# A change to a kernel

A Trainium2 kernel in raw Bass. Each change is traced through the code before it is run; then its result is given, and at the end why.

## The inputs

From the reference program:

~~~python
D_MODEL = 1024
BATCH = 1
SEQ = 1024
DEPTH = 1
A_GROUPS = 4
A_GROUP_CH = 128
A_CHUNK = 128
A_WIDTH = A_GROUPS * A_GROUP_CH
B_HEADS = 4
B_HEAD_DIM = 128
B_CONV = 4
B_CHUNK = 64
B_WIDTH = B_HEADS * B_HEAD_DIM
C_PATTERNS = ((128, 1), (512, 4), (2048, 16))
C_GROUPS = 3
C_HEADS = 4
C_HEAD_DIM = 128
C_BLOCK = 128
C_WIDTH = C_HEADS * C_HEAD_DIM
C_QK_W = C_GROUPS * C_WIDTH
REL_BUCKETS = 32
REL_MAX_DIST = 2048
N_BRANCH = 3
BRANCH_W = 512
N_IN = 2 * A_WIDTH + 4 * B_WIDTH + 2 * B_HEADS + 2 * C_QK_W + C_WIDTH + N_BRANCH * D_MODEL
MOE_GROUPS = 4
MOE_EXPERTS_PER_GROUP = 8
MOE_EXPERTS = MOE_GROUPS * MOE_EXPERTS_PER_GROUP
MOE_TOPK = 2
MOE_FF = 512
MOE_BLOCK = 128
EPS = 1e-6
kernel_name = 'hybrid_gated_parallel_mixers_hier_moe'
~~~

The reference program's inputs, by name, type and shape:

~~~text
x: float32 [1, 1024, 1024]
norm_mix_g: float32 [1, 1024]
w_in: float32 [1, 1024, 9736]
a_ln_g: float32 [1, 512]
a_ln_b: float32 [1, 512]
a_w_s: float32 [1, 4, 128, 128]
a_b_s: float32 [1, 4, 128]
b_conv_w: float32 [1, 4, 1536]
b_a_log: float32 [1, 4]
b_dt_bias: float32 [1, 4]
b_norm_g: float32 [1, 128]
rel_bias: float32 [32, 12]
w_branch: float32 [1, 3, 512, 1024]
w_out: float32 [1, 1024, 1024]
norm_ffn_g: float32 [1, 1024]
w_group: float32 [1, 1024, 4]
w_expert: float32 [1, 1024, 32]
w1: float32 [1, 32, 1024, 512]
w3: float32 [1, 32, 1024, 512]
w2: float32 [1, 32, 512, 1024]
final_norm_g: float32 [1024]
~~~

## The kernel

This version passes the check below. Parts that the changes do not touch are left out, as marked.

~~~python
import math
from contextlib import ExitStack
import numpy as np
import concourse.bass as bass
from concourse import mybir
F32 = mybir.dt.float32
F32R = mybir.dt.float32r
I32 = mybir.dt.int32
ALU = mybir.AluOpType
ACT = mybir.ActivationFunctionType
AX = mybir.AxisListType.X
P = 128
T = 1024
D = 1024
NT = T // P
KD = D // P
EPS = 1e-6
HALF = 512
# ... lines 19 to 22 left out
X_GROUPS = ((0, 1), (1, 2), (2, 4), (4, 8))
# ... lines 24 to 46 left out
HD = 128
# ... lines 48 to 59 left out
NX = 32
# ... lines 61 to 65 left out
class Region:
    def __init__(self, nc, base):
        self.nc, self.at = nc, base
    def __call__(self, name, shape, dt=F32):
        size = 4 * int(np.prod(shape[1:]))
        t = self.nc.alloc_sbuf_tensor_at(name, list(shape), dt, offset=self.at)
        self.at += (size + 31) // 32 * 32
        return t
# ... lines 74 to 80 left out
    at = 0
    for (window, dil), cols in zip(PATTERNS, BAND_COLS):
# ... lines 83 to 99 left out
    def link(self, ins):
        ins.then_inc(self.sem, 1)
        self.n += 1
        self.eng.wait_ge(self.sem, self.n if self.i is None else self.i * self.per + self.n)
def build(nc, x, w_in_t, w_first, g_mix, a_ws_t, a_bs, a_gb, sel, relb, conv_w, b_hv, b_ng, b_masks, w_br, w_o, g_ffn, w_r, iotas, tok_ids, w_e, g_fin, out):
    ctx = ExitStack()
    with ctx:
# ... lines 107 to 114 left out
        ss = const("ss", [P, NT])
        rs = const("rs", [P, NT])
        ba = const("ba", [P, NT, 8])
        rs_t = const("rs_t", [P, NT])
# ... lines 119 to 145 left out
        END_CONST = const.at
        low = Region(nc, END_CONST)
# ... lines 148 to 165 left out
        psum = ctx.enter_context(nc.psum_tensor("psum", [P, 8 * HALF], F32))
        ps = [psum[:, b * HALF:(b + 1) * HALF] for b in range(8)]
# ... lines 168 to 172 left out
        nd = nc.dram_tensor("attention_scratch", [NH, T, 3 * (HD + 2)], F32).ap()
# ... lines 174 to 237 left out
        s_ss = sem("sums_of_squares")
        s_ms = sem("mean_squares")
        s_rt = sem("roots")
# ... lines 241 to 285 left out
        S = rb("S", [P, NH, P])
# ... lines 287 to 344 left out
        def banks4(b):
            return ps[b].rearrange("p (h n) -> p h n", h=NH)
# ... lines 347 to 379 left out
        XB_AT = rx2.at
# ... lines 381 to 415 left out
        ohb_over = Region(nc, DTMP_AT)("r_ohb_over", [P, 2 * NT, N_OVER])
        goh = rr("r_goh", [P, NT, 4])
        cand = Region(nc, rr.at)("r_cand", [P, NT, 8])
        selt = rr("r_selt", [P, 3, 4, 8])
        oh = rr("r_oh", [P, 2, NT, 8])
        assert rr.at <= TEMP_AT + 4 * (6 * NH * P + 3 * T + 2 * HALF), rr.at
# ... lines 422 to 444 left out
        s_cnt = sem("expert_counts")
# ... lines 446 to 449 left out
        FF = HD * NH
        rm = Region(nc, LATE)
# ... lines 452 to 458 left out
        e_raw = rm("e_raw", [P, 6, 4 * FF])
        e_h = rm("e_h", [P, 6, 4 * FF], F32R)
        e_l = rm("e_l", [P, 6, 4 * FF], F32R)
        xT_h = rm("xT_h", [P, KD, P], F32R)
        xT_l = rm("xT_l", [P, KD, P], F32R)
        sg = rm("sg", [P, FF])
        assert rm.at <= XB_AT, (rm.at, XB_AT)
        rm2 = Region(nc, XB_AT)
        xb = rm2("xb", [P, D])
        hid = rm2("hid", [P, FF])
        hT2_h = rm2("hT2_h", [P, 4, P], F32R)
        hT2_l = rm2("hT2_l", [P, 4, P], F32R)
        yb = rm2("yb", [P, D])
        rq = Region(nc, E_AT + 4 * (2 * 6 + 4) * 4 * FF)
        ohp_over = rq("r_ohp_over", [P, 2 * NT, P])
        rq2 = Region(nc, E_AT + 4 * (6 + 4) * 4 * FF)
        opad = rq2("r_opad", [P, NX], I32)
        opadf = rq2("r_opadf", [P, NX])
        opre = rq2("r_opre", [P, 2, NX // 2 + NX])
# ... lines 478 to 482 left out
        print("RM2", rm2.at, XB_AT, rm.at, X2_AT)
        assert rm2.at <= TEMP_AT + 4 * (6 * NH * P + 3 * T + 2 * HALF) + 4 * D and rq2.at <= E_AT + 4 * 2 * 6 * 4 * FF
        h2s = nc.dram_tensor("h2_scratch", [2 * T, D], F32).ap()
        ybs = nc.dram_tensor("expert_rows", [2 * T, D], F32).ap()
        s_er = [sem(f"expert_weights_loaded{c}") for c in range(6)]
        s_eh13, s_eh2 = sem("up_weights_high"), sem("down_weights_high")
        s_el13, s_el2 = sem("up_weights_low"), sem("down_weights_low")
        s_e13 = sem("up_chunks_used")
# ... lines 491 to 497 left out
        s_xl = sem("rows_low")
        s_si = sem("silu")
        s_hd = sem("hidden")
        s_th = sem("hidden_transposed")
        s_hh2 = sem("hidden_high")
        s_hl2 = sem("hidden_low")
        s_ye = sem("expert_rows_out")
        s_ys = sem("expert_rows_stored")
        rf = Region(nc, E_AT)
        yg = rf("yg", [P, NT, 2, D])
        diag = rf("diag", [P, NT, 2, P])
        fjunk = rf("fjunk", [P, D])
        assert rf.at <= E_AT + 4 * 10 * 4 * FF
# ... lines 511 to 517 stand in the diff
        s_fx = sem("final_gain_loaded")
        s_f3 = sem("x3_made")
        s_fo = sem("output_made")
        s_out = sem("output_stored")
        block = ctx.enter_context(nc.Block())
        def mm3(out_ap, lh, ll, rh, rl, first, last):
            nc.tensor.matmul(out_ap, ll, rh, start=first, stop=False)
            nc.tensor.matmul(out_ap, lh, rl, start=False, stop=False)
            return nc.tensor.matmul(out_ap, lh, rh, start=False, stop=last)
# ... lines 527 to 536 left out
        def _(sp):
# ... lines 538 to 636 left out
            def load_chunk(b, e, c):
                src = w_e[bass.ds(e, 1), c].rearrange("a s p f -> p (a s) f")
                sp.dma_start(e_raw[:, c].rearrange("p (s f) -> p s f", s=2), src).then_inc(s_er[c], 16)
            def load_expert(b, e, chunks):
                for c in chunks:
                    sp.wait_ge(*((s_el13, b * 4 + (c - 3)) if c < 4 else (s_el2, b * 2 + (c - 5))))
# ... lines 643 to 661 left out
            sp.dma_start(gfin[:], g_fin).then_inc(s_fx, 16)
# ... lines 663 to 666 left out
            for t in FINAL:
                sp.wait_ge(s_fo, FINAL.index(t) + 1)
                sp.dma_start(out[t * P:(t + 1) * P, :], x3[:, t]).then_inc(s_out, 16)
            sp.wait_ge(s_out, 16 * NT)
        @block.gpsimd
        def _(pool):
# ... lines 673 to 699 left out
            def table(h):
# ... lines 701 to 703 left out
                for g in range(3):
                    n, end = BAND_COLS[g], BAND_ALL - BAND_AT[g]
                    for first, cols, rows_ in ((0, slice(0, n), P),) if g < 2 else ((0, slice(HD // 2, HD), HD // 2), (HD // 2, slice(0, HD // 2), HD // 2)):
                        pool.dma_start(c_tab[first:first + rows_, end - n + cols.start:end - n + cols.stop],
                                       bass.AP(tensor=frs.tensor, offset=(4 * g + h) * BIAS_LEN + at + first + cols.start,
                                               ap=[[1, rows_], [1, cols.stop - cols.start]])).then_inc(s_ctab, 16)
# ... lines 710 to 720 left out
            def rows_stored(j):
# ... lines 722 to 724 left out
                one, four, sixteen = (nd[h, :, g * (HD + 2):(g + 1) * (HD + 2)] for g in range(3))
                pool.dma_start(one[t * P:(t + 1) * P], row[:, 0]).then_inc(done, 16)
# ... lines 727 to 800 left out
            def store(b, first=False):
# ... lines 802 to 805 left out
                pool.wait_ge(s_ye, b * 2 + 2)
# ... lines 807 to 824 left out
            with pool.Fori(NX, NX + N_OVER) as b:
                with pool.If(b < nb):
# ... lines 827 to 830 left out
                    pool.wait_ge(s_ye, b * 2 + 2)
# ... lines 832 to 838 left out
        def _(act):
            junk = psum[:, 6 * HALF:8 * HALF]
            def x_squares(t):
# ... lines 842 to 844 left out
                nc.scalar.activation(junk, xs[:, t], ACT.Square, accum_out=ss[:, t:t + 1]).then_inc(s_ss0, 1)
            def x_root(n):
                act.wait_ge(s_ms0, n + 1)
                tiles = slice(*X_GROUPS[n])
                nc.scalar.activation(rs[:, tiles], ss[:, tiles], ACT.Sqrt).then_inc(s_rt0, 1)
            def w_high(c):
# ... lines 851 to 853 left out
                nc.scalar.copy(chunk_cols(w_h[:, c % 2], c), chunk_cols(wraw, c)).then_inc(s_wh, 1)
            def h_high(t):
                for q in range(2):
                    n = 2 * t + q
                    act.wait_ge(s_xt, n + 1)
                    nc.scalar.copy(hT_h[:, 4 * q:4 * q + 4, t * P:(t + 1) * P], banks4(2 + n % 4)).then_inc(s_hh, 1)
            def evacuate(n):
# ... lines 861 to 864 left out
                if c == 0:
                    nc.scalar.copy(cv[:, g, CW:2 * CW], bank[:, 0:CW])
                    nc.scalar.copy(ba[:, g], bank[:, CW:CWX]).then_inc(s_ev, 1)
                elif c < CH_VA:
                    nc.scalar.copy(cv[:, 2 * g:2 * g + 2, 0:CW], two).then_inc(s_ev, 1)
                elif c < CH_U:
                    for a in range(2):
                        t = 2 * g + a
                        ins = nc.scalar.activation(av[:, t, (c - CH_VA) * CW:(c - CH_VA + 1) * CW], two[:, a], ACT.Gelu_apprx_tanh,
                                                   accum_out=a_sum2[:, c - CH_VA, t:t + 1])
# ... lines 875 to 878 left out
                else:
# ... lines 880 to 889 left out
                    elif CH_QK <= c < CH_Z and (c - CH_QK) % 3:
                        d = 4 ** ((c - CH_QK) % 3)
                        o = stage[:, r % RING].rearrange("p (r b q) -> p b r q", r=d, b=2)[:, g % 2]
                        nc.scalar.copy(o, bank.rearrange("p (q r) -> p r q", r=d)).then_inc(s_ev, 1)
                    else:
                        nc.scalar.copy(o, bank).then_inc(s_ev, 1)
            def v_squares(t):
# ... lines 897 to 899 left out
                nc.scalar.activation(ps[6], av[:, t], ACT.Square, bias=a_sum[:, t:t + 1], accum_out=a_sq[:, t:t + 1]).then_inc(s_asq, 1)
            def conv_silu(n):
                act.wait_ge(s_bconv, n + 1)
                nc.scalar.activation(co[:, n % 2], co[:, n % 2], ACT.Silu).then_inc(s_bsilu, 1)
                if n < NQ:
# ... lines 905 to 907 left out
                    nc.scalar.activation(b_sq[:, n % 2], co[:, n % 2], ACT.Square).then_inc(s_bsq, 1)
# ... lines 909 to 924 left out
            def probs_out(j):
# ... lines 926 to 929 left out
                nc.scalar.copy(c_pt[:, j % 2, 0:n], psum[:, 4 * HALF:4 * HALF + n]).then_inc(s_pt2, 1)
# ... lines 931 to 938 left out
            def rows_out(j):
                act.wait_ge(s_pv, j + 1)
                nc.scalar.copy(c_row[:, j % 3, :, 0:HD], ps[6][:, 0:3 * HD].rearrange("p (g n) -> p g n", g=3)).then_inc(s_yc, 1)
# ... lines 942 to 944 left out
            def rows_turned(h, r):
# ... lines 946 to 948 left out
                nc.scalar.copy(c_yt[:, r * HALF:(r + 1) * HALF], ps[7]).then_inc(s_yo, 1)
# ... lines 950 to 976 left out
            for n in range(FIRST_GROUPS, N_SLOT):
# ... lines 978 to 993 left out
                if n == A_SQ_SLOT + NT:
                    act.wait_ge(s_avs, 1)
                    nc.scalar.activation(a_sq[:], a_sq[:], ACT.Sqrt).then_inc(s_art, 1)
# ... lines 997 to 1019 left out
            def r_out(i, l, u):
                act.wait_ge(s_tr, 12 * i + 2 * (l - 1) + u + 1)
                nc.scalar.copy(Ri[:, (2 * i + u) % 4], banks4(2 + u)).then_inc(s_r, 1)
            def vn_out(t):
                act.wait_ge(s_v, t + 1)
                nc.scalar.copy(vn[:, t % 2], banks4(7)).then_inc(s_vn, 1)
            def o_out(t):
# ... lines 1027 to 1029 left out
                nc.scalar.copy(o_sb[:, t % 4], banks4(7)).then_inc(s_oe, 1)
# ... lines 1031 to 1033 left out
                nc.scalar.activation(o_sq[:, t % 2], o_sb[:, t % 4], ACT.Square, scale=float(HD) ** -0.5).then_inc(s_oq, 1)
# ... lines 1035 to 1045 left out
            def y_high(br, k):
                act.wait_ge(s_yl, 16 * (br + 1))
                nc.scalar.copy(y_h[br % 2][:, k], y_raw[br % 2][:, k]).then_inc(s_yh, 1)
            def branch_high(m):
                act.wait_ge(s_br[m % 3], 16 * (m // 3 + 1))
                nc.scalar.copy(br_h[:, m % 3], br_raw[:, m % 3]).then_inc(s_bh, 1)
# ... lines 1052 to 1054 left out
            def wo_high(k):
                act.wait_ge(s_wor, 16 * (k + 1))
                nc.scalar.copy(wo_h[:, k], wo_raw[:, k]).then_inc(s_woh, 1)
            def m_high(k):
                for h in range(2):
                    tok = slice(h * HALF, (h + 1) * HALF)
                    act.wait_ge(s_mg, 2 * (2 * NB + k) + h + 1)
                    nc.scalar.copy(m_h[:, k, tok], merged[:, k, tok]).then_inc(s_mh, 1)
            def h2_out(t):
                for q in range(2):
# ... lines 1065 to 1067 left out
                    nc.scalar.copy(h2T[:, t % 2, 4 * q:4 * q + 4], banks4(q)).then_inc(s_h2, 1)
# ... lines 1069 to 1105 left out
            for m in range(3 * NB):
# ... lines 1107 to 1113 left out
                if m in WO_AT:
                    wo_high(WO_AT.index(m))
                if br == 2:
                    m_high(k)
            for t in range(NT):
# ... lines 1119 to 1123 left out
                nc.scalar.activation(junk2[:], x2[:, t], ACT.Square, accum_out=ss[:, t:t + 1]).then_inc(s_q2, 1)
                act.wait_ge(s_m2, t + 1)
                nc.scalar.activation(rs[:, t:t + 1], ss[:, t:t + 1], ACT.Sqrt).then_inc(s_r2, 1)
            h2_out(NT - 1)
            def high(b, c, peeled):
                act.wait_ge(s_er[c], b * 16 + 16)
                if not peeled:
                    if c < 4:
                        act.wait_ge(s_e13, b * 4 + (c - 3))
                    else:
                        act.wait_ge(s_e2, b * 2 + (c - 5))
                nc.scalar.copy(e_h[:, c], e_raw[:, c]).then_inc(s_eh13 if c < 4 else s_eh2, 1)
            def rows_high(b):
                for r in range(2):
                    act.wait_ge(s_tx, b * 2 + (r + 1))
                    nc.scalar.copy(xT_h[:, 4 * r:4 * r + 4], banks4(r)).then_inc(s_xh, 1)
            def silu(b):
                act.wait_ge(s_e13, b * 4 + 2)
                if not (isinstance(b, int) and b == 0):
                    act.wait_ge(s_hd, b)
                nc.scalar.activation(sg[:], ps[2], ACT.Silu).then_inc(s_si, 1)
            def hidden_high(b):
                act.wait_ge(s_th, b + 1)
                nc.scalar.copy(hT2_h[:], banks4(6)).then_inc(s_hh2, 1)
            def rows_out(b, first):
                if not first:
                    act.wait_ge(s_ys, b * 16)
                for r in range(2):
                    act.wait_ge(s_e2, b * 2 + 2)
                    nc.scalar.copy(yb[:, r * HALF:(r + 1) * HALF], ps[4 + r]).then_inc(s_ye, 1)
# ... lines 1154 to 1172 stand in the diff
                silu(b)
                rows_high(b + 1)
                high(b + 1, 3, False)
                rows_out(b - 1, first)
                hidden_high(b)
                for c in range(4, 6):
                    high(b, c, False)
# ... lines 1180 to 1189 stand in the diff
            act.wait_ge(s_rd1, OVER_READ)
            nb = act.value_load(bexp[0:1, N_OVER:N_OVER + 1], min_val=NX, max_val=NX + N_OVER)
            with act.Fori(NX, NX + N_OVER) as b:
                with act.If(b < nb):
                    act.wait_ge(s_e2, b * 2)
                    for c in range(4):
                        high(b, c, False)
                    rows_high(b)
                    silu(b)
                    hidden_high(b)
                    for c in range(4, 6):
# ... lines 1201 to 1221 stand in the diff
            cd = Chain(dve, s_cd)
            def x_mean(n):
                four = slice(*X_GROUPS[n])
                dve.wait_ge(s_ss0, X_GROUPS[n][1])
                nv.tensor_scalar(ss[:, four], ss[:, four], 1.0 / D, EPS, ALU.mult, ALU.add).then_inc(s_ms0, 1)
                dve.wait_ge(s_rt0, n + 1)
                cd.link(nv.reciprocal(rs[:, four], rs[:, four]))
                cd.link(nv.scalar_tensor_tensor(rs_t[:, four], ss[:, four], -0.5, rs[:, four], ALU.mult, ALU.mult))
                cd.link(nv.tensor_tensor(rs_t[:, four], rs_t[:, four], rs[:, four], ALU.mult))
                nv.scalar_tensor_tensor(rs[:, four], rs_t[:, four], 1.5, rs[:, four], ALU.add, ALU.mult).then_inc(s_rs0, 1)
                dve.wait_ge(s_rs0, n + 1)
            def x_normalized(t):
                dve.wait_ge(s_grow, 16)
                nv.scalar_tensor_tensor(xs[:, t], xs[:, t], rs[:, t:t + 1], grow[:], ALU.mult, ALU.mult).then_inc(s_xn, 1)
            def h_low(t):
                for q in range(2):
                    n = 2 * t + q
                    o = (slice(None), slice(4 * q, 4 * q + 4), slice(t * P, (t + 1) * P))
                    dve.wait_ge(s_hh, n + 1)
                    nv.tensor_tensor(hT_l[o], banks4(2 + n % 4), hT_h[o].bitcast(F32), ALU.subtract).then_inc(s_hl, 1)
            def w_low(c):
                dve.wait_ge(s_wh, c + 1)
                nv.tensor_tensor(chunk_cols(w_l[:, c % 2], c), chunk_cols(wraw, c), chunk_cols(w_h[:, c % 2], c).bitcast(F32), ALU.subtract).then_inc(s_wl, 1)
            def bias_out():
                for b in range(2):
                    w = min(HALF, BIAS_LEN - b * HALF)
                    dve.wait_ge(s_frmm, b + 1)
                    nv.tensor_copy(c_fr[:, b * HALF:b * HALF + w], ps[2 + b][0:12, 0:w]).then_inc(s_fr, 1)
# ... lines 1250 to 1254 left out
            def v_roots():
                dve.wait_ge(s_asq, NT)
                nv.tensor_scalar(a_sq[:], a_sq[:], 1.0 / NC, EPS, ALU.mult, ALU.add).then_inc(s_avs, 1)
                dve.wait_ge(s_art, 1)
                cd.link(nv.reciprocal(a_sq[:], a_sq[:]))
# ... lines 1260 to 1265 left out
            def y_gated(n):
                o = a_u[:, n % NH, (n // NH) * HALF:(n // NH + 1) * HALF]
                dve.wait_ge(s_asv, n + 1)
                dve.wait_ge(s_ev, groups_done(CH_B - 1))
                sv, g = banks4(2 + n % 4), n % NH
# ... lines 1271 to 1290 left out
            def small_math(part):
                if part == 0:
# ... lines 1293 to 1297 left out
                    nv.tensor_scalar(qs[:], ps[7][:, 0:NT * NQ].rearrange("p (t n) -> p t n", n=NQ), EPS, None, ALU.add).then_inc(s_bm, 1)
# ... lines 1299 to 1312 left out
                elif part == 3:
# ... lines 1314 to 1316 left out
                    nv.tensor_tensor(gall[:, 1], gall[:, 1], gall[:, 0], ALU.subtract).then_inc(s_bm, 1)
# ... lines 1318 to 1355 left out
            def group_maxima(h):
                dve.wait_ge(s_cr, 16 * (h + 1))
                cd.link(nv.reduce_max(c_mx[:], c_all[:, :, :, HD], AX))
                nv.tensor_tensor(c_w[:], c_all[:, :, :, HD], c_mx[:].to_broadcast([P, NT, 3]), ALU.subtract).then_inc(s_cm, 1)
# ... lines 1360 to 1440 left out
            def decayed(t, a):
                b = 6 if t == 1 else 4
                dve.wait_ge(s_kk, 2 * t + 1 + a)
                if a == 0:
                    dve.wait_ge(s_de, t + 1)
                    nv.tensor_tensor(AT[:, t % 6], decay[:, t % 2], banks4(b), ALU.mult).then_inc(s_al, 1)
                else:
                    nv.tensor_tensor(LT[:, t % 4], decay[:, t % 2], banks4(b + 1), ALU.mult).then_inc(s_al, 1)
# ... lines 1449 to 1453 left out
            def masked(i, l, u):
                dve.wait_ge(s_pp, 12 * i + 2 * (l - 1) + u + 1)
                nv.tensor_tensor(Pm[:, u], banks4(u), bheads(b_lev[:, 1 + l]), ALU.mult).then_inc(s_p, 1)
            def corrected(i, l, u):
                dve.wait_ge(s_x, 12 * i + 2 * (l - 1) + u + 1)
                o = Di[:, (2 * i + u) % 4] if l < LEVELS - 1 else Ri[:, (2 * i + u) % 4]
                nv.tensor_tensor(o, o, banks4(u), ALU.subtract).then_inc(s_d, 1)
# ... lines 1461 to 1471 left out
            def o_norm(t, part):
                y, o = o_y[:, t % 4], o_t[:, t % 2]
                if part == 1:
# ... lines 1475 to 1478 left out
                    nv.scalar_tensor_tensor(o, banks4(b), EPS, y, ALU.add, ALU.mult).then_inc(s_n1, 1)
# ... lines 1480 to 1491 left out
            def y_low(br, k):
                u = br % 2
                dve.wait_ge(s_yh, NH * br + k + 1)
                nv.tensor_tensor(y_l[u][:, k], y_raw[u][:, k], y_h[u][:, k].bitcast(F32), ALU.subtract).then_inc(s_yl2, 1)
            def branch_low(m):
                u = m % 3
                dve.wait_ge(s_bh, m + 1)
                nv.tensor_tensor(br_l[:, u], br_raw[:, u], br_h[:, u].bitcast(F32), ALU.subtract).then_inc(s_bl, 1)
# ... lines 1500 to 1510 left out
            def wo_low(k):
                dve.wait_ge(s_woh, k + 1)
                nv.tensor_tensor(wo_l[:, k], wo_raw[:, k], wo_h[:, k].bitcast(F32), ALU.subtract).then_inc(s_wol, 1)
            def m_low(k):
                for h in range(2):
                    tok = slice(h * HALF, (h + 1) * HALF)
                    dve.wait_ge(s_mh, 2 * k + h + 1)
                    nv.tensor_tensor(m_l[:, k, tok], merged[:, k, tok], m_h[:, k, tok].bitcast(F32), ALU.subtract).then_inc(s_ml, 1)
            nv.memset(S[:], 0.0).then_inc(s_su, 1)
            nv.memset(eps_col[:], EPS).then_inc(s_eps, 1)
# ... lines 1521 to 1630 left out
            def row_tile(t):
                one = slice(t, t + 1)
# ... lines 1633 to 1638 left out
                nv.tensor_scalar(ss[:, one], ss[:, one], 1.0 / D, EPS, ALU.mult, ALU.add).then_inc(s_m2, 1)
# ... lines 1640 to 1648 left out
                nv.scalar_tensor_tensor(xn2[:, t % 2], x2[:, t], rs[:, one], gffn[:], ALU.mult, ALU.mult).then_inc(s_xn2, 1)
# ... lines 1650 to 1662 left out
            def route(n):
                t0, t1 = ROUTE_GROUPS[n]
                S, g = slice(t0, t1), t1 - t0
# ... lines 1666 to 1690 left out
            def placed(n):
                t0, t1 = ROUTE_GROUPS[n]
                S, g = slice(t0, t1), t1 - t0
# ... lines 1694 to 1700 left out
                for_pairs = dsum[:, :, S].rearrange("p a (t n) -> p a t n", n=1).to_broadcast([P, 2, g, P])
                r.link(nv.tensor_tensor(o[:, 0:2 * g].rearrange("p (a t) n -> p a t n", a=2), for_pairs,
                                        iotp[:].rearrange("p (a t n) -> p a t n", a=1, t=1).to_broadcast([P, 2, g, P]), ALU.is_equal))
                assert r.n == PLACED[n], r.n
# ... lines 1705 to 1716 stand in the diff
                Z = NX // 2
                r.link(nv.tensor_copy(opre[:, 0, Z:], opadf[:]))
                for a in range(5):
                    src, dst, d = opre[:, a % 2], opre[:, 1 - a % 2], 1 << a
                    r.link(nv.tensor_tensor(dst[:, Z:], src[:, Z:], src[:, Z - d:Z + NX - d], ALU.add))
                ends = opre[:, 1, Z:]
                r.link(nv.tensor_tensor(opadf[:], ends, opadf[:], ALU.subtract))
                r.link(nv.tensor_tensor(otmp[:], O[:], opadf[:].rearrange("p (a t n) -> p a t n", a=1, t=1).to_broadcast([P, 2, NT, NX]), ALU.mult))
# ... lines 1725 to 1768 left out
            def low(b, c):
                dve.wait_ge(*((s_eh13, b * 4 + (c + 1)) if c < 4 else (s_eh2, b * 2 + (c - 3))))
                nv.tensor_tensor(e_l[:, c], e_raw[:, c], e_h[:, c].bitcast(F32),
                                 ALU.subtract).then_inc(s_el13 if c < 4 else s_el2, 1)
            def rows_low(b):
                for r_ in range(2):
                    dve.wait_ge(s_xh, b * 2 + (r_ + 1))
                    nv.tensor_tensor(xT_l[:, 4 * r_:4 * r_ + 4], banks4(r_), xT_h[:, 4 * r_:4 * r_ + 4].bitcast(F32),
                                     ALU.subtract).then_inc(s_xl, 1)
            def hidden(b):
                dve.wait_ge(s_si, b + 1)
                dve.wait_ge(s_e13, b * 4 + 4)
                if not (isinstance(b, int) and b == 0):
                    dve.wait_ge(s_th, b)
                nv.tensor_tensor(hid[:], sg[:], ps[3], ALU.mult).then_inc(s_hd, 1)
            def hidden_low(b):
# ... lines 1785 to 1803 stand in the diff
            def down_low(b):
                for c in range(4, 6):
                    low(b, c)
            def dve_block(b):
                next_low(b)
                hidden(b)
# ... lines 1810 to 1818 stand in the diff
            assert r.n == OVER_READ, r.n
# ... lines 1820 to 1828 stand in the diff
            cd.link(nv.tensor_scalar(m1[:], md[:], 1.0, None, ALU.add))
            cd.link(nv.reciprocal(m1[:], m1[:]))
            cd.link(nv.tensor_tensor(gates2[:, :, 0:1], gp[:], m1[:], ALU.mult))
            cd.link(nv.tensor_tensor(gates2[:, :, 1:2], gates2[:, :, 0:1], md[:], ALU.mult))
            nb = dve.value_load(bexp[0:1, N_OVER:N_OVER + 1], min_val=NX, max_val=NX + N_OVER)
            with dve.Fori(NX, NX + N_OVER) as b:
                with dve.If(b < nb):
                    for c in range(4):
                        low(b, c)
                    rows_low(b)
                    hidden(b)
                    hidden_low(b)
                    down_low(b)
            for t in SUMMED:
                for a in range(2):
                    ins = nv.tensor_scalar(diag[:, t, a], ident[:], gates2[:, t, a:a + 1], None, ALU.mult)
                ins.then_inc(s_dg, 1)
# ... lines 1846 to 1877 stand in the diff
            pe.wait_ge(s_cst, 3)
            def x_transposed(t):
                pe.wait_ge(s_xn, t + 1)
# ... lines 1881 to 1888 left out
            def first_chunk(t):
# ... lines 1890 to 1894 left out
                wh, wl, tile = chunk_cols(w_h[:, 0], 0), chunk_cols(w_l[:, 0], 0), slice(t * P, (t + 1) * P)
                for k in range(KD):
                    ins = mm3(ps[t % 2][:, 0:CWX], hT_h[:, k, tile], hT_l[:, k, tile], wh[:, k], wl[:, k], k == 0, k == KD - 1)
                ins.then_inc(s_grp, 1)
            def half_group(n, half):
# ... lines 1900 to 1905 left out
                if c < CH_U:
                    t = 2 * g + half
                    tile = slice(t * P, (t + 1) * P)
                    for k in range(KD):
                        ins = mm3(ps[n % 2][:, half * CW:(half + 1) * CW], hT_h[:, k, tile], hT_l[:, k, tile], wh[:, k], wl[:, k],
                                  k == 0, k == KD - 1)
                else:
                    a, tok = slice((g // 2) * P, (g // 2 + 1) * P), slice((g % 2) * HALF, (g % 2 + 1) * HALF)
                    for k in range(4 * half, 4 * half + 4):
                        ins = mm3(ps[n % 2], wh[:, k, a], wl[:, k, a], hT_h[:, k, tok], hT_l[:, k, tok], k == 0, k == KD - 1)
                if half == 1:
                    ins.then_inc(s_grp, 1)
            def bias_products():
# ... lines 1919 to 1921 left out
                for b in range(2):
                    w = min(HALF, BIAS_LEN - b * HALF)
                    mm(ps[2 + b][0:12, 0:w], c_relb[:], c_sel[:, b * HALF:b * HALF + w], start=True, stop=True).then_inc(s_frmm, 1)
# ... lines 1925 to 2185 left out
            def out_half(t, r):
                tile, cols = slice(t * P, (t + 1) * P), slice(r * HALF, (r + 1) * HALF)
# ... lines 2188 to 2238 left out
            def counts():
# ... lines 2240 to 2242 left out
                mm(o, ones[:], Osum[:, NT - 1], start=False, stop=True).then_inc(s_cnt, 1)
            def overflow_table():
                pe.wait_ge(s_rd1, OVER_PLACED)
                for n in range(2 * NT):
                    ins = mm(ps[7][:, 0:N_OVER], ohp_over[:, n], ohb_over[:, n], start=n == 0, stop=n == 2 * NT - 1)
                ins.then_inc(s_ovt, 1)
# ... lines 2249 to 2268 left out
            def up(b):
                pe.wait_ge(s_xl, b * 2 + 2)
                for c in range(4):
                    pe.wait_ge(s_el13, b * 4 + (c + 1))
                    if c % 2 == 0 and not (isinstance(b, int) and b == 0):
                        pe.wait_ge((s_si, s_hd)[c // 2], b)
                    for kk in range(4):
                        k, cols = 4 * (c % 2) + kk, slice(kk * FF, (kk + 1) * FF)
                        ins = mm3(ps[2 + c // 2], xT_h[:, k], xT_l[:, k], e_h[:, c, cols], e_l[:, c, cols], k == 0, k == KD - 1)
                    ins.then_inc(s_e13, 1)
            def rows_transposed(b, peeled):
                pe.wait_ge(s_xb, b * 16 + 16)
                for r in range(2):
                    if not peeled:
                        pe.wait_ge(s_xl, b * 2 + (r - 1))
                    for j in range(4):
# ... lines 2285 to 2295 stand in the diff
                        for r in range(2):
                            cols = slice(kk * D + r * HALF, kk * D + (r + 1) * HALF)
                            ins = mm3(ps[4 + r], hT2_h[:, k], hT2_l[:, k], e_h[:, at + c - 4, cols], e_l[:, at + c - 4, cols], k == 0, k == 3)
                    ins.then_inc(s_e2, 1)
            def hidden_transposed(b):
                pe.wait_ge(s_hd, b + 1)
                if not (isinstance(b, int) and b == 0):
                    pe.wait_ge(s_hl2, b)
                for k in range(4):
                    ins = nc.tensor.transpose(banks4(6)[:, k], hid[:, k * P:(k + 1) * P], ident[:])
                ins.then_inc(s_th, 1)
# ... lines 2307 to 2315 stand in the diff
            hidden_transposed(1)
            with pe.Fori(2, NX - 1) as b:
                up(b)
                rows_transposed(b + 1, False)
# ... lines 2320 to 2327 stand in the diff
            with pe.Fori(NX, NX + N_OVER) as b:
                with pe.If(b < nb):
                    rows_transposed(b, False)
                    up(b)
                    hidden_transposed(b)
                    down(b)
# ... lines 2334 to 2341 stand in the diff
def delta_masks():
    a, b = np.arange(P)[:, None], np.arange(P)[None, :]
    masks = [1.0 * (a <= b), np.where(a <= b, 0.0, NEG)]
    for l in range(LEVELS):
# ... lines 2346 to 2350 left out
    at = [6152, 512, 768, 0, 256] + list(range(1024, 2560, CW))
# ... lines 2352 to 2359 left out
def layout_experts(w1, w3, w2):
    out = np.empty((w1.shape[0], 6, 2, P, D), np.float32)
    for at, w in ((0, w1), (2, w3)):
        out[:, at:at + 2] = w.reshape(-1, 2, 2, 2, P, NC).transpose(0, 1, 2, 4, 3, 5).reshape(-1, 2, 2, P, D)
    out[:, 4:6] = w2.reshape(-1, 2, 2, P, D)
# ... lines 2365 to 2372 left out
def kernel(**inputs):
# ... lines 2374 to 2379 left out
    rows = dict(
# ... lines 2381 to 2383 left out
        g_mix=lay(np.broadcast_to(a["norm_mix_g"][0], (P, D))),
# ... lines 2385 to 2393 left out
        w_br=lay(a["w_branch"][0].reshape(3, NH, P, D // P, P).transpose(0, 3, 2, 1, 4)),
        w_o=lay(a["w_out"][0].reshape(KD, P, D)),
        g_ffn=lay(np.broadcast_to(a["norm_ffn_g"][0], (P, D))),
# ... lines 2397 to 2408 left out
~~~

## The check

Each version is built for the chip and then run in the instruction-level simulator with its race detector on. The run must end, and the outputs must be finite and agree with the reference within bounds. A version can fail by a data race, a semaphore race, a deadlock, NaN or inf, wrong values, a read of memory that it has not written, or a refusal by the build. The simulator fills memory that was never written with NaN and refuses most reads of bytes that still belong to an earlier tile.

## Change 1, to the kernel above

~~~diff
--- before.py
+++ after.py
@@ -511,7 +511,8 @@
         x3 = x2
         gfin = Region(nc, X2_AT - 4 * D)("gfin", [P, D])
         assert rm2.at <= X2_AT - 4 * D
-        FINAL, SUMMED = (1, 0, 3, 2, 5, 4, 6, 7), (0, 2, 4)
+        FINAL, SUMMED = (1, 0, 2, 3, 4, 5, 6, 7), (0, 2, 3, 4, 5, 6)
+        FINAL_GROUPS = ((0, 1), (1, 3), (3, 5), (5, 7), (7, 8))
         s_fg = [sem(f"rows_returned{t}") for t in range(NT)]
         s_dg = sem("gate_diagonals_made")
         s_fp = sem("rows_summed")
@@ -1154,19 +1155,19 @@
             for c in range(4):
                 high(0, c, True)
             rows_high(0)
-            for c in range(3):
+            high(1, 0, False)
+            silu(0)
+            for c in range(1, 3):
                 high(1, c, False)
-            silu(0)
             rows_high(1)
             high(1, 3, False)
             hidden_high(0)
             for c in range(4, 6):
                 high(0, c, True)
-            def last_high(b):
-                for c in range(4, 6):
-                    act.wait_ge(s_er[c], b * 16 + 16)
-                    act.wait_ge(s_e13, b * 4 + (c - 3))
-                    nc.scalar.copy(e_h[:, c - 4], e_raw[:, c]).then_inc(s_eh2, 1)
+            def last_high(b, c):
+                act.wait_ge(s_er[c], b * 16 + 16)
+                act.wait_ge(s_e13, b * 4 + (c - 3))
+                nc.scalar.copy(e_h[:, c - 4], e_raw[:, c]).then_inc(s_eh2, 1)
             def act_block(b, first):
                 for c in range(3):
                     high(b + 1, c, False)
@@ -1180,10 +1181,11 @@
             act_block(1, True)
             with act.Fori(2, NX - 1) as b:
                 act_block(b, False)
-            last_high(NX - 1)
             silu(NX - 1)
+            last_high(NX - 1, 4)
+            hidden_high(NX - 1)
+            last_high(NX - 1, 5)
             rows_out(NX - 2, False)
-            hidden_high(NX - 1)
             nc.scalar.activation(gd[:], gd[:], ACT.Exp).then_inc(s_gx, 1)
             nc.scalar.activation(md[:], md[:], ACT.Exp).then_inc(s_gx, 1)
             rows_out(NX - 1, False)
@@ -1201,21 +1203,22 @@
                         high(b, c, False)
                     rows_out(b, False)
             def x3_squares(n):
-                t = FINAL[n]
                 act.wait_ge(s_f3, n + 1)
                 if n:
                     act.wait_ge(s_ss, n)
-                nc.scalar.activation(fjunk[:], x3[:, t], ACT.Square, accum_out=ss[:, t:t + 1]).then_inc(s_ss, 1)
-            def x3_root(n):
-                t = FINAL[n]
-                act.wait_ge(s_ms, n + 1)
-                nc.scalar.activation(rs[:, t:t + 1], ss[:, t:t + 1], ACT.Sqrt).then_inc(s_rt, 1)
+                nc.scalar.activation(fjunk[:], x3[:, FINAL[n]], ACT.Square, accum_out=ss[:, n:n + 1]).then_inc(s_ss, 1)
+            def x3_root(i):
+                tiles = slice(*FINAL_GROUPS[i])
+                act.wait_ge(s_ms, i + 1)
+                nc.scalar.activation(rs[:, tiles], ss[:, tiles], ACT.Sqrt).then_inc(s_rt, 1)
             nc.scalar.activation(rs_t[:, 0:1], ones[:, 0:1], ACT.Sqrt).then_inc(s_rt, 1)
-            for n in range(NT):
-                x3_squares(n)
-                if n:
-                    x3_root(n - 1)
-            x3_root(NT - 1)
+            for i, (n0, n1) in enumerate(FINAL_GROUPS):
+                x3_squares(n0)
+                if i:
+                    x3_root(i - 1)
+                for n in range(n0 + 1, n1):
+                    x3_squares(n)
+            x3_root(len(FINAL_GROUPS) - 1)
         @block.vector
         def _(dve):
             nv = nc.vector
@@ -1705,12 +1708,13 @@
             def rows_of(at, n, table, z):
                 r.link(nv.tensor_scalar(z, table, 0.0, float(NO_ROW), ALU.is_equal, ALU.mult))
                 r.link(nv.scalar_tensor_tensor(ridx[:, at:at + n], z, -1.0, table, ALU.add, ALU.add))
+            def counts_read():
+                dve.wait_ge(s_cnt, 1)
+                r.link(nv.tensor_scalar(opadf[:], ps[3][:, NT * NX:(NT + 1) * NX], 1.0, -1.0, ALU.max, ALU.add))
             def overflow_places():
                 r.link(nv.memset(opre[:], 0.0))
                 r.link(nv.tensor_tensor(gd[:], lg[:, :, 0:4], gm[:].to_broadcast([P, NT, 4]), ALU.subtract))
                 r.link(nv.tensor_tensor(md[:], m2[:], m1[:], ALU.subtract))
-                dve.wait_ge(s_cnt, 1)
-                r.link(nv.tensor_scalar(opadf[:], ps[3][:, NT * NX:(NT + 1) * NX], 1.0, -1.0, ALU.max, ALU.add))
                 r.link(nv.tensor_copy(opad[:], opadf[:]))
                 r.link(nv.tensor_scalar(opad[:], opad[:], -P, None, ALU.bitwise_and))
                 r.link(nv.tensor_copy(opadf[:], opad[:]))
@@ -1785,19 +1789,18 @@
                 dve.wait_ge(s_hh2, b + 1)
                 nv.tensor_tensor(hT2_l[:], banks4(6), hT2_h[:].bitcast(F32), ALU.subtract).then_inc(s_hl2, 1)
             low(0, 0)
+            counts_read()
+            for c in range(1, 4):
+                low(0, c)
             rows_low(0)
-            low(0, 1)
             overflow_places()
-            low(0, 2)
-            low(0, 3)
             overflow()
             def next_low(b):
                 for c in range(3):
                     low(b + 1, c)
-            def last_low(b):
-                for c in range(4, 6):
-                    dve.wait_ge(s_eh2, b * 2 + (c - 3))
-                    nv.tensor_tensor(e_l[:, c - 4], e_raw[:, c], e_h[:, c - 4].bitcast(F32), ALU.subtract).then_inc(s_el2, 1)
+            def last_low(b, c):
+                dve.wait_ge(s_eh2, b * 2 + (c - 3))
+                nv.tensor_tensor(e_l[:, c - 4], e_raw[:, c], e_h[:, c - 4].bitcast(F32), ALU.subtract).then_inc(s_el2, 1)
             def next_rows_low(b):
                 rows_low(b + 1)
                 low(b + 1, 3)
@@ -1810,9 +1813,10 @@
                 next_rows_low(b)
                 hidden_low(b)
                 down_low(b)
+            hidden(0)
+            rows_low(1)
             next_low(0)
-            hidden(0)
-            next_rows_low(0)
+            low(1, 3)
             hidden_low(0)
             dve.wait_ge(s_ovt, 1)
             rows_of(NX, N_OVER, ps[7][:, 0:N_OVER], otab[:])
@@ -1820,9 +1824,10 @@
             down_low(0)
             with dve.Fori(1, NX - 1) as b:
                 dve_block(b)
-            last_low(NX - 1)
             hidden(NX - 1)
+            last_low(NX - 1, 4)
             hidden_low(NX - 1)
+            last_low(NX - 1, 5)
             dve.wait_ge(s_gx, 2)
             cd.link(nv.reduce_sum(gp[:], gd[:], AX))
             cd.link(nv.reciprocal(gp[:], gp[:]))
@@ -1846,32 +1851,38 @@
             def x3_made(n):
                 t = FINAL[n]
                 if t in SUMMED:
-                    dve.wait_ge(s_fp, SUMMED.index(t) + 1)
-                    nv.tensor_tensor(x3[:, t], x3[:, t], psum[:, SUMMED.index(t) * D:(SUMMED.index(t) + 1) * D], ALU.add).then_inc(s_f3, 1)
+                    k = SUMMED.index(t)
+                    dve.wait_ge(s_fp, k + 1)
+                    nv.tensor_tensor(x3[:, t], x3[:, t], psum[:, k % 4 * D:(k % 4 + 1) * D], ALU.add).then_inc(s_f3, 1)
                 else:
                     dve.wait_ge(s_fg[t], 32)
                     cd.link(nv.scalar_tensor_tensor(x3[:, t], yg[:, t, 0], gates2[:, t, 0:1], x3[:, t], ALU.mult, ALU.add))
                     nv.scalar_tensor_tensor(x3[:, t], yg[:, t, 1], gates2[:, t, 1:2], x3[:, t], ALU.mult, ALU.add).then_inc(s_f3, 1)
-            def x3_mean(n):
-                one = slice(FINAL[n], FINAL[n] + 1)
-                dve.wait_ge(s_ss, n + 1)
-                nv.tensor_scalar(ss[:, one], ss[:, one], 1.0 / D, EPS, ALU.mult, ALU.add).then_inc(s_ms, 1)
-            def x3_scaled(n):
-                t, one = FINAL[n], slice(FINAL[n], FINAL[n] + 1)
-                dve.wait_ge(s_rt, n + 2)
-                cd.link(nv.reciprocal(rs[:, one], rs[:, one]))
-                cd.link(nv.scalar_tensor_tensor(rs_t[:, one], ss[:, one], -0.5, rs[:, one], ALU.mult, ALU.mult))
-                cd.link(nv.tensor_tensor(rs_t[:, one], rs_t[:, one], rs[:, one], ALU.mult))
-                cd.link(nv.scalar_tensor_tensor(rs[:, one], rs_t[:, one], 1.5, rs[:, one], ALU.add, ALU.mult))
-                nv.scalar_tensor_tensor(x3[:, t], x3[:, t], rs[:, one], gfin[:], ALU.mult, ALU.mult).then_inc(s_fo, 1)
+            def x3_mean(i):
+                tiles = slice(*FINAL_GROUPS[i])
+                dve.wait_ge(s_ss, FINAL_GROUPS[i][1])
+                nv.tensor_scalar(ss[:, tiles], ss[:, tiles], 1.0 / D, EPS, ALU.mult, ALU.add).then_inc(s_ms, 1)
+            def x3_scaled(i):
+                tiles = slice(*FINAL_GROUPS[i])
+                dve.wait_ge(s_rt, i + 2)
+                cd.link(nv.reciprocal(rs[:, tiles], rs[:, tiles]))
+                cd.link(nv.scalar_tensor_tensor(rs_t[:, tiles], ss[:, tiles], -0.5, rs[:, tiles], ALU.mult, ALU.mult))
+                cd.link(nv.tensor_tensor(rs_t[:, tiles], rs_t[:, tiles], rs[:, tiles], ALU.mult))
+                cd.link(nv.scalar_tensor_tensor(rs[:, tiles], rs_t[:, tiles], 1.5, rs[:, tiles], ALU.add, ALU.mult))
+                for n in range(*FINAL_GROUPS[i]):
+                    t = FINAL[n]
+                    nv.scalar_tensor_tensor(x3[:, t], x3[:, t], rs[:, n:n + 1], gfin[:], ALU.mult, ALU.mult).then_inc(s_fo, 1)
             dve.wait_ge(s_fx, 16)
-            for n in range(NT + 2):
-                if n < NT:
+            for i, (n0, n1) in enumerate(FINAL_GROUPS):
+                x3_made(n0)
+                if i:
+                    x3_mean(i - 1)
+                for n in range(n0 + 1, n1):
                     x3_made(n)
-                if 1 <= n <= NT:
-                    x3_mean(n - 1)
-                if 2 <= n:
-                    x3_scaled(n - 2)
+                if i:
+                    x3_scaled(i - 1)
+            x3_mean(len(FINAL_GROUPS) - 1)
+            x3_scaled(len(FINAL_GROUPS) - 1)
         @block.tensor
         def _(pe):
             mm = nc.tensor.matmul
@@ -2285,11 +2296,12 @@
                         k = 4 * r + j
                         ins = nc.tensor.transpose(ps[r][:, j * P:(j + 1) * P], xb[:, k * P:(k + 1) * P], ident[:])
                     ins.then_inc(s_tx, 1)
-            def down(b, at=4):
-                pe.wait_ge(s_hl2, b + 1)
-                if not (isinstance(b, int) and b == 0):
-                    pe.wait_ge(s_ye, b * 2)
-                for c in range(4, 6):
+            def down(b, at=4, parts=(4, 5)):
+                if parts[0] == 4:
+                    pe.wait_ge(s_hl2, b + 1)
+                    if not (isinstance(b, int) and b == 0):
+                        pe.wait_ge(s_ye, b * 2)
+                for c in parts:
                     pe.wait_ge(s_el2, b * 2 + (c - 3))
                     for kk in range(2):
                         k = 2 * (c - 4) + kk
@@ -2307,9 +2319,9 @@
             rows_transposed(0, True)
             unused_products(1, 4)
             up(0)
-            overflow_table()
             rows_transposed(1, False)
             hidden_transposed(0)
+            overflow_table()
             up(1)
             rows_transposed(2, False)
             down(0)
@@ -2320,8 +2332,9 @@
                 down(b - 1)
                 hidden_transposed(b)
             up(NX - 1)
-            down(NX - 2)
+            down(NX - 2, parts=(4,))
             hidden_transposed(NX - 1)
+            down(NX - 2, parts=(5,))
             down(NX - 1, at=0)
             pe.wait_ge(s_rd1, OVER_READ)
             nb = pe.value_load(bexp[0:1, N_OVER:N_OVER + 1], min_val=NX, max_val=NX + N_OVER)
@@ -2334,8 +2347,10 @@
             for n, t in enumerate(SUMMED):
                 pe.wait_ge(s_dg, n + 1)
                 pe.wait_ge(s_fg[t], 32)
+                if n >= 4:
+                    pe.wait_ge(s_f3, FINAL.index(SUMMED[n - 4]) + 1)
                 for r in range(2):
-                    b, cols = 2 * n + r, slice(r * HALF, (r + 1) * HALF)
+                    b, cols = 2 * (n % 4) + r, slice(r * HALF, (r + 1) * HALF)
                     mm(ps[b], diag[:, t, 0], yg[:, t, 0, cols], start=True, stop=False)
                     ins = mm(ps[b], diag[:, t, 1], yg[:, t, 1, cols], start=False, stop=True)
                 ins.then_inc(s_fp, 1)
~~~

### Trace

1. Hunks, in order.
- FINAL, SUMMED and FINAL_GROUPS: six tiles go through the PE instead of three, and the root math is grouped.
- ACT head: `high(1, 0)`, then `silu(0)`, then the other chunks. `last_high` is split per chunk.
- ACT tail: `silu(31)`, `last_high(31,4)`, `hidden_high(31)`, `last_high(31,5)`, `rows_out(30)`.
- ACT final: `ss` and `rs` columns are indexed by n; s_ms and s_rt count groups.
- DVE: `counts_read` (s_cnt, ps[3], `opadf`) moves ahead of `low(0,1..3)`. `rows_low(0)` follows the lows. `hidden(0)` and `rows_low(1)` come before `next_low(0)`.
- DVE tail: `hidden(31)`, `last_low(4)`, `hidden_low(31)`, `last_low(5)`.
- DVE final: grouped means and scalings, with psum slot `k % 4`.
- PE: `down` gains `parts`. `overflow_table` goes after `hidden_transposed(0)`. The tail is up(31), down(30) part 4, hidden_transposed(31), down(30) part 5, down(31). The summed rows reuse bank pairs behind an s_f3 wait.

2. Head, counts. Can `up(0)` overwrite ps[3] before `counts_read`? `up(0)` at c = 2 waits `s_el13` >= 3. `low(0,2)` is issued on DVE after the `r.link` wait of `counts_read`, so the read is complete. The number of links in `r` is the same as before (one moved), so an OVER_PLACED threshold past both positions keeps its meaning. `opadf` lies from chunk 10 of the expert area, that is in `e_h[:, 4:6]` if E_AT is the base of `e_raw`. The line that sets E_AT is left out. `high(0,4)` on ACT follows `hidden_high(0)`, which needs s_th >= 1, then s_hd >= 1, then `hidden(0)`, issued after `overflow()`. That write is held back. Earlier users of the `opadf` bytes are in lines left out.

3. Head, cycle search.
- PE `up(0)` needs s_xl 2 and s_el13 1..4; all come from DVE before `overflow_places`.
- `rows_transposed(1)` needs s_xl 1 and 2.
- `hidden_transposed(0)` needs s_hd 1. `hidden(0)` needs s_si 1 and s_e13 4. ACT `silu(0)` comes after `high(1,0)`, which needs s_e13 >= 1 and the load of chunk 0; that load is released by `low(0,0)`.
- `overflow_table` needs s_rd1, raised before `hidden(0)`.
- `rows_low(1)` needs s_xh 4. ACT `rows_high(1)` follows `high(1,2)` (s_e13 >= 3) and needs s_tx 4 from `rows_transposed(1)`.
- DVE waits s_ovt only after `hidden_low(0)`, and PE issues the table right after s_th = 1.

No cycle shows in the printed lines. The table's operand `ohp_over` sits in the e_l chunk 4 area, and `down_low(0)` comes after the s_ovt wait.

4. Tail, the weights. `last_high(31,4)` writes `e_h[:,0]` after s_e13 >= 31*4+1 = 125, the count when `up(31)` has finished c = 0. Chunk 5 waits 126, so `e_h[:,1]` is free. The s_eh2 count is 62 after block 30, then 63 and 64; `last_low` waits 63 and 64. `e_l[:,0]` is covered through the same s_e13. On the PE, `down(31, at=0)` waits s_el2 63 and 64. The weights hold.

5. Tail, deadlock. `hidden(31)` needs s_si 32, s_e13 128 and s_th 31. ACT `silu(31)` needs s_e13 126 and s_hd 31. `down(30, parts=(4,))` needs s_hl2 31, s_ye 60 and s_el2 61; the ACT and DVE blocks with b = 30 raise all of them. `hidden_transposed(31)` needs s_hd 32. `rows_out(30)` needs s_e2 62, from part 5. All of this moves forward.

6. Tail, the hidden operand. Who still reads `hT2_h` when `hidden_high(31)` writes it? `hT2_h` is `[P, 4, P]` with one buffer. The PE order is now:
`down(NX - 2, parts=(4,))`
`hidden_transposed(NX - 1)`
`down(NX - 2, parts=(5,))`
Part 5 has c = 5, k = 2*(5-4)+kk = 2 and 3, and issues `mm3(ps[4 + r], hT2_h[:, k], hT2_l[:, k], ...)` for block 30. So `hT2_h[:,2:4]` of block 30 is read after the transposes of block 31.
The writer is `act.wait_ge(s_th, b + 1)` with b = 31, that is s_th >= 32, then `nc.scalar.copy(hT2_h[:], banks4(6))`. s_th reaches 32 at the last transpose, before the part-5 matmuls. PE program order puts those matmuls behind the increment, not ahead of it.

7. Does an earlier ACT wait cover it? Before `hidden_high(31)` ACT waits for:
- `silu(31)`: s_e13 126, s_hd 31.
- `last_high(31,4)`: s_er[4] 512, s_e13 125.
- From the block with b = 30: `rows_out(29)` with s_e2 60; `high(30,4)` and `high(30,5)` with s_e2 59 and 60, since `b * 2 + (c - 5)` at b = 30 gives 59 and 60.

Completion of part 5 raises s_e2 to 62. The first ACT wait for 62 is in `rows_out(NX - 2)`, now behind `hidden_high(NX - 1)`. In the old text `rows_out(30)` stood first, and the whole of `down(30)` also preceded `hidden_transposed(31)`, so s_th implied it. Both orderings are gone. The loads behind s_er[4] wait on s_el2, not s_e2, so the DMA route gives nothing either.

8. The low half: `hidden_low(31)` waits s_hh2 >= 32, raised by that same ACT copy, then writes all of `hT2_l`. DVE waits before it are s_th 31, s_si, s_e13 and s_eh2 63; none carries s_e2 62. This is a second unordered pair, with the part-5 reads of `hT2_l[:,2:4]`. In time, s_el2 62 is old by then, so part 5 starts as soon as the transposes are issued, while ACT's copy starts on s_th. The accesses lie side by side; values of expert block 30 may be spoiled too.

9. Final part. For n = 4 the PE reuses banks 0 and 1 (t = 5) after s_f3 >= FINAL.index(0)+1 = 2, the add of tile 0. n = 5 uses banks 2 and 3 (t = 6) after s_f3 >= FINAL.index(2)+1 = 3, the add of tile 2. DVE makes tiles 1, 0, 2 before it needs s_fp 5, so there is no cycle. Banks 6 and 7 are new here (n = 3, t = 4): the last ACT reads of ps[6] come before DVE `hidden_low`, which precedes the diagonals, and `pe.wait_ge(s_dg, n + 1)` covers them. s_dg rises once per tile, six in all. `diag` has NT rows.

10. Groups. Group 1 is columns 1..2: s_ss >= 3, s_ms 2, s_rt >= 3 with the extra first Sqrt counted. `x3_squares(3)` writes `ss[:,3]`, disjoint from the mean of 1:3. Output tile n goes out at s_fo n+1 in FINAL order, matching `sp`. The last group (7, 8) waits s_ss 8 and s_rt 6. This part is sound.

11. Weighing. The head and the final part close on printed waits. The tail does not: the copy into `hT2_h` by `hidden_high(31)` and the part-5 reads of block 30 have no ordering on any schedule, and `hidden_low(31)` repeats it for `hT2_l`. A race detector should report this before any comparison of values; wrong values would be only the consequence. The forecast is a data race on `hT2_h`.

Verdict before the run: it fails with a data race (chance of passing: 4 in 100).

### Result

The version failed with a data race.

~~~text
RaceCondition: Single-core race (core 0)
WRITE(hT2_h_209) without proper synchronization with prior op READ(hT2_h_209) which is PE instruction #9308, but this WRITE is only synchronized with PE instructions through #9302.
Prior Instruction I-13489 :  PE Matmult out=[dt.float32@psum_set+2560:[[4096, 128], [1, 512]]] in=[dt.float32r@e_h_202_set+10752:[[12288, 128], [1, 512]], dt.float32r@hT2_h_209_set+256:[[512, 128], [1, 128]]] start_tensor_calc=False stop_tensor_calc=False tile_size=(128, 128) tile_position=(0, 0) 
Current Instruction I-3043 : ACT TensorCopy wait:S[hidden_transposed]>=32 out=[dt.float32r@hT2_h_209_set:[[512, 128], [1, 512]]] in=[dt.float32@psum_set+3072:[[4096, 128], [1, 512]]]  update:S[hidden_high]++1
~~~

## Trying a fix

Steps 6 and 7 found this fault: ACT's TensorCopy, waiting only for hidden_transposed>=32, is ordered after PE through #9302, while read #9308 at e_h +10752 is part 5 of block 30. ACT needs s_e2 >= 62 before `hidden_high(NX - 1)`; through s_hh2 that also mends step 8's `hT2_l` pair.

~~~diff
--- before.py
+++ after.py
@@ -1184,4 +1184,5 @@
             silu(NX - 1)
             last_high(NX - 1, 4)
+            act.wait_ge(s_e2, (NX - 1) * 2)
             hidden_high(NX - 1)
             last_high(NX - 1, 5)
~~~

Part 5 raises s_e2 to 62, so both writes of the hidden operand follow its reads. The new wait makes no cycle: part 5 needs s_el2 62, raised by `down_low(30)`, and the transposes need s_hd 32, which follows `silu(31)`; both precede the wait. No count or space changes. The PE order of the change stays. The remaining risk is a fault in the grouped final part that the stopped run never reached, though its printed waits close. Chance of passing: 88 in 100.

The patched version passed the check.

The run confirms that the added wait orders the block 31 copy behind part 5, and that the head and the grouped final part pass the check; the patched version was not run on a chip. The patch cures the fault and gives up only the overlap of that copy, and of what follows it, with part 5. "both precede the wait" is false of `down_low(30)`: it runs on DVE, and only its ACT producers, `high(30, 4)` and `high(30, 5)`, precede the wait in the ACT stream.

## Why change 1 failed

The deciding rule is from the Trainium skill's architecture page: engines synchronize only through semaphores. The increment of `s_th` to 32 orders only what stands before it in the PE stream. Before the change, the whole of `down(NX - 2)` preceded the transposes, so `s_th` covered its reads. A chip would be exposed to the same overwrite (not run).

The trace in hindsight. Steps 6 and 7 decided it and hold: the part-5 reads stand after the increment to 32, and the ACT waits before the copy reach only s_e2 60.

Step 8's second pair, `hidden_low(31)` against the part-5 reads of `hT2_l`, is not named by the message, but the code shows it. In the patched version that write waits for s_hh2 32, which the ACT copy raises only after s_e2 62. The patched version keeps the head order and the final groups, so its passing run bears out steps 2, 3, 9 and 10 for the checker. Step 2 rested on left-out lines for E_AT and for earlier users of the `opadf` bytes.

To carry over. When a consumer of a single-buffered operand is split and the next block's producer is placed between its parts, check that the overwrite is ordered, by its own wait, by an earlier wait on its engine or through another engine, after an increment that follows the last part's reads. A wait that has moved behind the write no longer gives this order.
